# A change to a kernel

A Trainium2 kernel in Tile for eight cores. Each change is traced through the code before it is run; then its result is given, and at the end why.

## The inputs

From the reference program:

~~~python
D_MODEL = 1024
BATCH = 1
SEQ = 2048
DEPTH = 1
ATTN_HEADS = 4
ATTN_HEAD_DIM = 64
ATTN_V_DIM = 2 * ATTN_HEAD_DIM
ATTN_WIDTH = ATTN_HEADS * ATTN_V_DIM
QK_COLS = ATTN_HEADS * 2 * ATTN_HEAD_DIM
Q_BLOCK = 128
CONV_CHANNELS = D_MODEL // 2
CONV_WIDTH = 31
N_BRANCHES = 2
IN_COLS = 2 * QK_COLS + ATTN_WIDTH + 2 * CONV_CHANNELS + N_BRANCHES * D_MODEL
N_GROUPS = 4
EXPERTS_PER_GROUP = 8
N_EXPERTS = N_GROUPS * EXPERTS_PER_GROUP
EXPERT_FF = D_MODEL // 2
TOP_K = 2
MOE_BLOCK = 128
PLE_DIM = 256
EPS = 1e-6
kernel_name = "hybrid_diffattn_conformer_hmoe_block"
~~~

## The kernel

This version passes the check below. Parts that the changes do not touch are left out, as marked.

~~~python
import contextlib
import concourse.bass as bass
import concourse.tile as tile
from concourse import mybir
BF = mybir.dt.bfloat16
F16 = mybir.dt.float16
F32 = mybir.dt.float32
I32 = mybir.dt.int32
ALU = mybir.AluOpType
AF = mybir.ActivationFunctionType
AX = mybir.AxisListType
RG = [list(range(8))]
EPS = 1e-6
BIG = 1.0e30
NBMAX = 11
NBFAST = 5
# ... lines 17 to 20 left out
def kernel(tc, ins, outs):
    nc = tc.nc
    V, S, G, T, SY = nc.vector, nc.scalar, nc.gpsimd, nc.tensor, nc.sync
    st = contextlib.ExitStack()
    def dbg(name, ap):
        if DBG is not None:
            DBG(tc, name, ap)
    def pool(name, bufs=1, side=None):
        return st.enter_context(tc.sbuf_pool(name=name, bufs=bufs, side=side))
    P = pool("persist", side="left")
    small = pool("small", bufs=2, side="left")
    mm_pool = st.enter_context(tc.psum_pool(name="mm", bufs=2))
    def mm(shape, dt=F32, tag="mm"):
        return mm_pool.tile(shape, dt, name=tag, tag=tag)
    x_in = ins["x"]
    w_in = ins["w_in"][0].rearrange("(k p) n -> p k n", p=128)
    pid_sy = SY.partition_id()
# ... lines 38 to 41 left out
    ident_h = P.tile([128, 128], F16, name="ident_h")
    ident_b = P.tile([128, 128], BF, name="ident_b")
    for t_ in (ident_h, ident_b):
        G.memset(t_[:], 0.0)
        G.affine_select(out=t_[:], in_=t_[:], pattern=[[-1, 128]], compare_op=ALU.not_equal, fill=1.0, base=0, channel_multiplier=1)
    mask_q = P.tile([128, 128], BF, name="mask_q")
    G.memset(mask_q[:], 0.0)
    G.affine_select(out=mask_q[:], in_=mask_q[:], pattern=[[-1, 128]], compare_op=ALU.is_ge, fill=-BIG, base=0, channel_multiplier=1)
    mask_k = P.tile([128, 128], BF, name="mask_k")
    G.memset(mask_k[:], 0.0)
    G.affine_select(out=mask_k[:], in_=mask_k[:], pattern=[[1, 128]], compare_op=ALU.is_ge, fill=-BIG, base=0, channel_multiplier=-1)
# ... lines 53 to 58 left out
    G.affine_select(out=tri[:], in_=tri[:], pattern=[[-1, 128]], compare_op=ALU.is_ge, fill=1.0, base=0, channel_multiplier=1)
# ... lines 60 to 74 left out
    V.tensor_scalar(out=hmask[:], in0=iota8[:, bass.ds(pid_v, 1)], scalar1=1.0, scalar2=None, op0=ALU.min)
    def rsqrt(src, n, where=None):
        where = where or small
# ... lines 78 to 80 left out
        V.tensor_scalar(out=ti[:], in0=src.bitcast(I32), scalar1=1, scalar2=None, op0=ALU.arith_shift_right)
        V.tensor_scalar(out=y[:].bitcast(I32), in0=ti[:], scalar1=-1.0, scalar2=float(0x5F3759DF), op0=ALU.mult, op1=ALU.add)
        for _ in range(2):
# ... lines 84 to 88 left out
    def mean_rstd(ss, n, inv):
        v = small.tile([128, n], F32, name="mr", tag=f"mr{n}")
        V.tensor_scalar(out=v[:], in0=ss, scalar1=inv, scalar2=EPS, op0=ALU.mult, op1=ALU.add)
        return rsqrt(v[:], n)
    def col_load(name, src, n):
        t_ = P.tile([128, n], BF, name=name + "_b")
        SY.dma_start(out=t_[:], in_=src)
        f = P.tile([128, n], F32, name=name)
        V.tensor_copy(out=f[:], in_=t_[:])
        return f
    def opened(name, bufs=1, side="right"):
        es = contextlib.ExitStack()
        return es, es.enter_context(tc.sbuf_pool(name=name, bufs=bufs, side=side))
    As, A = opened("a")
    LWs, LW = opened("lw")
    Ks, K_ = opened("kq")
    AWs, AW = opened("aw", bufs=2)
    E2s, E2 = opened("e2")
    E3s, E3 = opened("e3")
    E1s, E1 = opened("e1")
    xo = P.tile([128, 2, 1024], BF, name="xo")
    xh = E2.tile([128, 1024], BF, name="xh")
    SY.dma_start(out=xo[:], in_=x_in[0].rearrange("(b s p) d -> p s b d", b=2, p=128)[:, bass.ds(pid_sy, 1), :, :].rearrange("p s b d -> p (s b) d"))
    g_mix = col_load("g_mix", ins["norm_mix"][0].rearrange("(k p) -> p k", p=128), 8)
    SY.dma_start(out=xh[0:32, :], in_=x_in[0][bass.ds(halo_sy, 32), :])
    SY.dma_start(out=xh[32:64, :], in_=x_in[0][bass.ds(pid_sy * 128 + 992, 32), :])
    wqkv = E1.tile([128, 8, 1536], BF, name="wqkv")
    for j in (2, 0, 1):
        for q in range(2):
            SY.dma_start(out=wqkv[:, 4 * q : 4 * q + 4, 512 * j : 512 * j + 512], in_=w_in[:, 4 * q : 4 * q + 4, 512 * j : 512 * j + 512])
    w_c = LW.tile([128, 8, 1024], BF, name="w_c", tag="wbig")
    for q in range(4):
        SY.dma_start(out=w_c[:, 2 * q : 2 * q + 2, :], in_=w_in[:, 2 * q : 2 * q + 2, 1536:2560])
# ... lines 122 to 124 left out
    for b in range(2):
        G.memset(VV[b][:, :, 128:129], 1.0)
    aG = [A.tile([128, 8, 128], F16, name=f"aG{b}") for b in range(2)]
    wAll = [P.tile([128, 8, 32], F16, name=f"wAll{b}") for b in range(2)]
    tAll = [nc.dram_tensor(f"tAll{b}", [1024, 1024], F16) for b in range(2)]
    recv = [nc.dram_tensor(f"recv{b}", [1024, 1024], BF) for b in range(2)]
    yd = [nc.dram_tensor(f"yd{b}", [1024, 1024], BF) for b in range(2)]
    oAll = [nc.dram_tensor(f"oAll{b}", [1024, 1024], BF) for b in range(2)]
    CCs = contextlib.ExitStack()
    cc = CCs.enter_context(tc.collective(replica_groups=RG, shared_outs=[t_[:] for t_ in QA + KA + VV + aG + wAll] + [t_[:, :] for t_ in tAll + recv + oAll], sems=12))
    sems = list(cc.sems)
    def exchange(dst, src, acq, **pat):
        sm = sems.pop(0)
        inc = cc.remote_dma_broadcast_einops(dst, src, remote_sem=sm, **pat)
        cc.wait_inc(sm, inc, acquire=[acq])
    gqb = P.tile([128, 2, 2, 64], BF, name="gqb")
    SY.dma_start(out=gqb[:, 0], in_=ins["q_norm"][0:1].to_broadcast([128, 2, 64]))
    SY.dma_start(out=gqb[:, 1], in_=ins["k_norm"][0:1].to_broadcast([128, 2, 64]))
    gqk = P.tile([128, 2, 64], F32, name="gqk")
    V.scalar_tensor_tensor(out=gqk[:], in0=gqb[:, 0], scalar=0.125, in1=gqb[:, 1], op0=ALU.mult, op1=ALU.mult)
    uP = E2.tile([128, 2, 8, 128], F16, name="uP")
    uH = E2.tile([128, 8, 64], F16, name="uH")
    xg = E1.tile([128, 2, 2, 8, 128], F16, name="xg")
    rq = P.tile([128, 2], F32, name="rq")
    eq = P.tile([128, 2], F32, name="eq")
    gb8 = g_mix[:].unsqueeze(2)
    for b in (0, 1, 2):
        pp = 64 if b == 2 else 128
        src = xh[0:64, :] if b == 2 else xo[:, b, :]
# ... lines 154 to 160 stand in the diff
        if b < 2:
            u = E1.tile([128, 1024], F16, name="u", tag="u", bufs=2)
            r2 = small.tile([128, 2], F32, name="r2", tag="r2")
            V.tensor_scalar(out=r2[:, 1:2].bitcast(I32), in0=ms[:].bitcast(I32), scalar1=1, scalar2=None, op0=ALU.arith_shift_right)
            V.tensor_scalar(out=r2[:, 0:1].bitcast(I32), in0=r2[:, 1:2].bitcast(I32), scalar1=-1.0, scalar2=float(0x5F3759DF), op0=ALU.mult, op1=ALU.add)
            V.tensor_scalar(out=r2[:, 0:1].bitcast(I32), in0=r2[:, 0:1].bitcast(I32), scalar1=0x7F800000, scalar2=None, op0=ALU.bitwise_and)
            V.tensor_scalar(out=u[:], in0=src, scalar1=r2[:, 0:1], scalar2=None, op0=ALU.mult)
            pt = mm([128, 8, 128], F16)
            for k in range(8):
                T.transpose(pt[:, k, :], in_=u[:, k * 128 : (k + 1) * 128], identity=ident_h[:])
            V.tensor_tensor(out=xg[:, b, 0], in0=pt[:], in1=gb8.to_broadcast([128, 8, 128]), op=ALU.mult)
            x32 = E1.tile([128, 8, 128], F32, name="x32", tag="x32")
            V.tensor_tensor(out=x32[:], in0=pt[:], in1=gb8.to_broadcast([128, 8, 128]), op=ALU.mult)
# ... lines 174 to 181 left out
        u = E1.tile([128, 1024], F16, name="u", tag="u", bufs=2)
        V.tensor_scalar(out=u[0:pp, :], in0=src, scalar1=r[0:pp, :], scalar2=None, op0=ALU.mult)
        pt = mm([128, 8, 128], F16)
        for k in range(8):
            T.transpose(pt[:, k, 0:pp], in_=u[0:pp, k * 128 : (k + 1) * 128], identity=ident_h[0:pp, 0:pp])
        dst = uH if b == 2 else uP[:, b]
        V.tensor_tensor(out=dst[:], in0=pt[:, :, 0:pp], in1=gb8.to_broadcast([128, 8, pp]), op=ALU.mult)
    for b in range(2):
        raw = E1.tile([128, 2, 8, 64], F32, name="raw", tag="raw")
        for c in (2, 0, 1):
            pv = mm([128, 512], tag="s2" if c == 2 else "s1")
            nl = 1 if c == 2 else 2
            for l in range(nl):
                for k in range(8):
                    T.matmul(pv[:], lhsT=xg[:, b, l, k, :], rhs=wqkv[:, k, c * 512 : (c + 1) * 512], start=(l == 0 and k == 0), stop=(l == nl - 1 and k == 7))
            if c < 2:
                S.activation(out=raw[:, c], in_=pv[:].rearrange("p (s d) -> p s d", d=64), func=AF.Copy)
            else:
                vs = E1.tile([128, 4, 2, 128], F16, name="vs", tag="vs")
                for m in range(2):
                    S.activation(out=vs[:, :, m, :], in_=pv[:].rearrange("p (h v) -> p h v", h=4), func=AF.Copy, scale=rq[:, b : b + 1])
        sq = E1.tile([128, 16, 64], F16, name="sq", tag="sq")
        rawf = raw[:].rearrange("p c s d -> p (c s) d")
        S.activation(out=sq[:], in_=rawf, func=AF.Square, scale=0.25)
        ssq = small.tile([128, 16], F32, name="ssq", tag="ssq")
        V.tensor_reduce(out=ssq[:], in_=sq[:], axis=AX.X, op=ALU.add)
        V.tensor_scalar(out=ssq[:], in0=ssq[:], scalar1=0.25, scalar2=eq[:, b : b + 1], op0=ALU.mult, op1=ALU.add)
        rs = rsqrt(ssq[:], 16)
        V.tensor_tensor(out=rawf, in0=rawf, in1=rs[:].unsqueeze(2).to_broadcast([128, 16, 64]), op=ALU.mult)
# ... lines 211 to 213 left out
        V.tensor_tensor(out=rq_, in0=rq_, in1=gqk[:].rearrange("p m d -> p (m d)").unsqueeze(1).to_broadcast([128, 4, 128]), op=ALU.mult)
        V.tensor_copy(out=t1[:, :, 0, :], in_=raw[:, 0])
        S.activation(out=t1[:, :, 1, :], in_=raw[:, 1], func=AF.Copy)
        S.activation(out=t2[:, :, 0, :], in_=raw[:, 1], func=AF.Copy)
        V.tensor_tensor(out=t2[:, :, 1, :], in0=raw[:, 0], in1=t1[:, :, 0, :], op=ALU.subtract)
# ... lines 219 to 222 left out
        for tsrc, f in ((t1, f1), (t2, f2)):
            pt = mm([128, 8, 128], F16, tag="acc")
            for j in range(8):
                T.transpose(pt[:, j, :], in_=tsrc[:, j].rearrange("p m d -> p (m d)"), identity=ident_h[:])
            if f is f1:
                V.tensor_copy(out=f[:], in_=pt[:])
            else:
                S.activation(out=f[:], in_=pt[:], func=AF.Copy)
        sm = sems.pop(0)
        inc = 0
        for dst, src in (
            (QA[b][0:64], f1[0:64]),
            (KA[b][64:128], f1[64:128]),
            (KA[b][0:64], f2[0:64]),
            (QA[b][64:128], f2[64:128]),
            (VV[b][:, :, 0:128], vs[:].rearrange("p h m v -> p (h m) v")),
        ):
            inc += cc.remote_dma_broadcast_einops(dst, src, remote_sem=sm, rearrange="R p S f -> S p R f")
        cc.wait_inc(sm, inc, acquire=[QA[b][:], KA[b][:], VV[b][:]])
# ... lines 242 to 248 stand in the diff
    for j, n in enumerate(("lambda_q1", "lambda_k1", "lambda_q2", "lambda_k2")):
        SY.dma_start(out=lamv[:, j, :], in_=ins[n][0:1, :].to_broadcast([128, 64]))
    lprod = P.tile([128, 2, 64], F32, name="lprod")
    V.tensor_tensor(out=lprod[:], in0=lamv[:, 0::2, :], in1=lamv[:, 1::2, :], op=ALU.mult)
    lsum = P.tile([128, 2], F32, name="lsum")
    V.tensor_reduce(out=lsum[:], in_=lprod[:], axis=AX.X, op=ALU.add)
    S.activation(out=lsum[:], in_=lsum[:], func=AF.Exp)
    nlam = P.tile([128, 1], F32, name="nlam")
    V.tensor_tensor(out=nlam[:], in0=lsum[:, 1:2], in1=lsum[:, 0:1], op=ALU.subtract)
    V.tensor_scalar(out=nlam[:], in0=nlam[:], scalar1=-0.2, scalar2=None, op0=ALU.add)
    m65 = [P.tile([128, 4, 65], F16, name=f"m65_{j}") for j in range(4)]
    for j in range(4):
        G.memset(m65[j][:], 0.0)
    aS = [AW.tile([128, 8, 128], F16, name=f"aS{b}", bufs=1) for b in range(2)]
    def keys(j, n):
        return KA[j // 8][:, j % 8 : j % 8 + n, :]
    def attn_max(b, g):
        mt = m65[2 * b + g]
        mx = AW.tile([128, 4, 4], F32, name="mx", tag="mx")
        for e in range(4):
            i = 4 * g + e
            chunks = [(4 * c, min(4, 8 * b + i + 1 - 4 * c)) for c in range((8 * b + i + 4) // 4)]
            for ch, (j, nb) in enumerate(chunks):
                n = nb * 128
                last = ch == len(chunks) - 1
                ps = mm([128, 512], tag="s1")
                T.matmul(ps[:, 0:n], lhsT=QA[b][:, i, :], rhs=keys(j, nb), start=True, stop=not last)
                if last:
                    T.matmul(ps[:, n - 128 : n], lhsT=ident_b[:], rhs=mask_q[:], start=False, stop=True)
                V.tensor_reduce(out=mx[:, e, ch : ch + 1], in_=ps[:, 0:n], axis=AX.X, op=ALU.max)
            V.tensor_reduce(out=mt[:, e, 64:65], in_=mx[:, e, 0 : len(chunks)], axis=AX.X, op=ALU.max, negate=True)
        pm = mm([128, 4, 128], F16, tag="s1")
        for e in range(4):
            T.transpose(pm[0:65, e, :], in_=mt[:, e, :], identity=ident_h[:])
        V.tensor_copy(out=QA[b][64:65, 4 * g : 4 * g + 4, :], in_=pm[64:65])
    def attn_out(b, g):
        acc = [mm([128, 2, 132], tag="acc") for _ in range(2)]
        for kb in range(8 * b + 4 * g + 4):
# ... lines 287 to 289 left out
            p2 = mm([128, 512], tag="s2")
            T.matmul(p2[:, 0:n], lhsT=keys(kb, 1), rhs=QA[b][:, 4 * g + e0 : 4 * g + 4, :], start=True, stop=not diag)
            if diag:
                T.matmul(p2[:, 0:128], lhsT=ident_b[:], rhs=mask_k[:], start=False, stop=True)
            pT = AW.tile([128, 512], F16, name="pT", tag="pT", bufs=3)
            S.activation(out=pT[:, 0:n], in_=p2[:, 0:n], func=AF.Exp, bias=lns[:])
            for e in range(e0, 4):
                T.matmul(acc[e // 2][:, e % 2, 0:129], lhsT=pT[:, (e - e0) * 128 : (e - e0 + 1) * 128], rhs=VV[kb // 8][:, kb % 8, 0:129], start=(kb == 0 and e % 2 == 0), stop=(kb == 8 * b + 4 * g + e), skip_group_check=True)
        for a in range(2):
            rl = AW.tile([128, 2, 1], F32, name="rl", tag="rl")
            V.reciprocal(out=rl[:], in_=acc[a][:, :, 128:129])
            V.tensor_tensor(out=aS[b][:, 4 * g + 2 * a : 4 * g + 2 * a + 2, :], in0=acc[a][:, :, 0:128], in1=rl[:].to_broadcast([128, 2, 128]), op=ALU.mult)
    def attention(b):
# ... lines 303 to 311 stand in the diff
    SY.dma_start(out=cw[:], in_=ins["conv_w"][0])
    cwT = E2.tile([128, 4, 31], F32, name="cwT")
    for ct in range(4):
        pt = mm([128, 32], BF)
        T.transpose(pt[:, 0:31], in_=cw[:, ct * 128 : (ct + 1) * 128], identity=ident_b[0:31, 0:31])
        V.tensor_copy(out=cwT[:, ct, :], in_=pt[:, 0:31])
    bci = col_load("bci", ins["b_conv_in"][0].rearrange("(k p) -> p k", p=128), 8)
    V.tensor_scalar(out=bci[:, 4:8], in0=bci[:, 4:8], scalar1=0.5, scalar2=None, op0=ALU.mult)
    cvb = col_load("cvb", ins["conv_b"][0].rearrange("(k p) -> p k", p=128), 4)
    clg = col_load("clg", ins["conv_ln_g"][0].rearrange("(k p) -> p k", p=128), 4)
    clb = col_load("clb", ins["conv_ln_b"][0].rearrange("(k p) -> p k", p=128), 4)
    V.tensor_scalar(out=clg[:], in0=clg[:], scalar1=0.5, scalar2=None, op0=ALU.mult)
    V.tensor_scalar(out=clb[:], in0=clb[:], scalar1=0.5, scalar2=None, op0=ALU.mult)
    bco = col_load("bco", ins["b_conv_out"][0].rearrange("(k p) -> p k", p=128), 8)
    bg = col_load("bg", ins["b_gate"][0].rearrange("(k p) -> p k", p=128), 16)
    V.tensor_scalar(out=bg[:], in0=bg[:], scalar1=0.5, scalar2=None, op0=ALU.mult)
    cT = E2.tile([128, 4, 2, 160], F16, name="cT")
    for ct in range(4):
        pa = mm([128, 2, 160])
        pg = mm([128, 2, 160])
        for ps, c0 in ((pg, 512 + ct * 128), (pa, ct * 128)):
            for k in range(8):
                T.matmul(ps[:, :, 32:160], lhsT=w_c[:, k, c0 : c0 + 128], rhs=uP[:, :, k, :], start=(k == 0), stop=(k == 7))
            for k in range(8):
                T.matmul(ps[:, :, 0:32], lhsT=w_c[:, k, c0 : c0 + 128], rhs=uH[:, k, :], start=(k == 0), stop=(k == 7))
        th = E3.tile([128, 2, 160], F32, name="th", tag="th", bufs=2)
        S.activation(out=th[:], in_=pg[:], func=AF.Tanh, scale=0.5, bias=bci[:, 4 + ct : 5 + ct])
# ... lines 339 to 371 stand in the diff
        for j0, nj in ((0, 8), (8, 8), (16, 8), (24, 7)):
            dg = E2.tile([128, 8, 128], BF, name="dg", tag="dg", bufs=5)
            (V if (j0 // 8) % 2 else G).tensor_tensor(
                out=dg[:, 0:nj, :],
                in0=ident_b[:].unsqueeze(1).to_broadcast([128, nj, 128]),
                in1=cwT[:, ct, j0 : j0 + nj].unsqueeze(2).to_broadcast([128, nj, 128]),
                op=ALU.mult,
            )
            for j in range(j0, j0 + nj):
                T.matmul(pc[:], lhsT=dg[:, j - j0, :], rhs=cT[:, ct, :, 2 + j : 130 + j], start=(j == 0), stop=(j == 30))
        S.activation(out=cv[:, 0, ct, :], in_=pc[:], func=AF.Identity, bias=cvb[:, ct : ct + 1])
        V.tensor_tensor(out=cv[:, 1, ct, :], in0=cv[:, 0, ct, :], in1=cv[:, 0, ct, :], op=ALU.mult)
    pst = mm([128, 2, 256])
    for ct in range(4):
        T.matmul(pst[:, 0, :], lhsT=ones_ln[:], rhs=cv[:, 0, ct, :], start=(ct == 0), stop=(ct == 3))
    for ct in range(4):
        T.matmul(pst[:, 1, :], lhsT=ones_ln[:], rhs=cv[:, 1, ct, :], start=(ct == 0), stop=(ct == 3))
    mu = E4.tile([128, 2, 256], F32, name="mu")
    V.tensor_copy(out=mu[:], in_=pst[:])
    var = E4.tile([128, 256], F32, name="var")
    V.tensor_tensor(out=var[:], in0=mu[:, 0, :], in1=mu[:, 0, :], op=ALU.mult)
    V.tensor_tensor(out=var[:], in0=mu[:, 1, :], in1=var[:], op=ALU.subtract)
    V.tensor_scalar(out=var[:], in0=var[:], scalar1=0.0, scalar2=EPS, op0=ALU.max, op1=ALU.add)
    rv_ = rsqrt(var[:], 256, E4)
    xn = E4.tile([128, 4, 256], F32, name="xn")
    V.tensor_tensor(out=xn[:], in0=cv[:, 0], in1=mu[:, 0, :].unsqueeze(1).to_broadcast([128, 4, 256]), op=ALU.subtract)
    V.tensor_tensor(out=xn[:], in0=xn[:], in1=rv_[:].unsqueeze(1).to_broadcast([128, 4, 256]), op=ALU.mult)
    c2 = cv[:, 0]
    for ct in range(4):
        th = E4.tile([128, 256], F32, name="th2", tag="th2", bufs=2)
        V.tensor_scalar(out=xn[:, ct, :], in0=xn[:, ct, :], scalar1=clg[:, ct : ct + 1], scalar2=clb[:, ct : ct + 1], op0=ALU.mult, op1=ALU.add)
# ... lines 403 to 408 stand in the diff
        for k in range(4):
# ... lines 410 to 424 stand in the diff
        SY.dma_start(out=t_[:], in_=src.to_broadcast([128, 1024]))
        return t_
    gffn = bcast_load("gffn", ins["norm_ffn"][0:1, :])
    gple = bcast_load("gple", ins["norm_ple"][0:1, :])
    wr = P.tile([128, 8, 36], BF, name="wr")
    SY.dma_start(out=wr[:, :, 0:4], in_=ins["w_router_group"][0].rearrange("(k p) n -> p k n", p=128))
    SY.dma_start(out=wr[:, :, 4:36], in_=ins["w_router_expert"][0].rearrange("(k p) n -> p k n", p=128))
    br = P.tile([1, 36], BF, name="br")
    SY.dma_start(out=br[:, 0:4], in_=ins["b_router_group"][0:1, :])
# ... lines 434 to 440 stand in the diff
    def row_T(src, dst):
        pt = mm([128, 8, 128], F16)
        for k in range(8):
            T.transpose(pt[:, k, :], in_=src[:, k * 128 : (k + 1) * 128], identity=ident_h[:])
        V.tensor_copy(out=dst, in_=pt[:])
    def rt(shape, name, dt=F32):
        return R_.tile(shape, dt, name=name, tag=name)
    def route_half(bsel):
        bb = slice(bsel, bsel + 1)
        gl = L[:, bb, 0:4]
        el = L[:, bb, 4:36].rearrange("p b (g e) -> p b g e", g=4)
        gmax = rt([128, 1, 1], "gmax")
        V.tensor_reduce(out=gmax[:], in_=gl, axis=AX.X, op=ALU.max)
        gmask = rt([128, 1, 4], "gmask")
        V.tensor_tensor(out=gmask[:], in0=gl, in1=gmax[:].to_broadcast([128, 1, 4]), op=ALU.is_equal)
        gs = rt([128, 1, 4], "gs")
        V.tensor_tensor(out=gs[:], in0=gl, in1=gmax[:].to_broadcast([128, 1, 4]), op=ALU.subtract)
        S.activation(out=gs[:], in_=gs[:], func=AF.Exp)
        gsum = rt([128, 1, 1], "gsum")
        V.tensor_reduce(out=gsum[:], in_=gs[:], axis=AX.X, op=ALU.add)
        V.reciprocal(out=gsum[:], in_=gsum[:])
        em = rt([128, 1, 4, 8], "em")
        V.tensor_tensor(out=em[:], in0=el, in1=gmask[:].unsqueeze(3).to_broadcast([128, 1, 4, 8]), op=ALU.mult)
        e8 = rt([128, 1, 8], "e8")
        V.tensor_reduce(out=e8[:], in_=em[:].rearrange("p b g e -> p b e g"), axis=AX.X, op=ALU.add)
        m1 = rt([128, 1, 1], "m1")
        V.tensor_reduce(out=m1[:], in_=e8[:], axis=AX.X, op=ALU.max)
        k1 = rt([128, 1, 2, 8], "k1")
        V.tensor_tensor(out=k1[:, :, 0, :], in0=e8[:], in1=m1[:].to_broadcast([128, 1, 8]), op=ALU.is_equal)
        e9 = rt([128, 1, 8], "e9")
        V.scalar_tensor_tensor(out=e9[:], in0=k1[:, :, 0, :], scalar=-BIG, in1=e8[:], op0=ALU.mult, op1=ALU.add)
        m2 = rt([128, 1, 1], "m2")
        V.tensor_reduce(out=m2[:], in_=e9[:], axis=AX.X, op=ALU.max)
        V.tensor_tensor(out=k1[:, :, 1, :], in0=e9[:], in1=m2[:].to_broadcast([128, 1, 8]), op=ALU.is_equal)
        wgt = rt([128, 1, 2], "wgt")
        V.tensor_tensor(out=wgt[:, :, 1:2], in0=m2[:], in1=m1[:], op=ALU.subtract)
        S.activation(out=wgt[:, :, 1:2], in_=wgt[:, :, 1:2], func=AF.Exp)
        V.tensor_scalar(out=wgt[:, :, 0:1], in0=wgt[:, :, 1:2], scalar1=1.0, scalar2=None, op0=ALU.add)
        V.reciprocal(out=wgt[:, :, 0:1], in_=wgt[:, :, 0:1])
        V.tensor_tensor(out=wgt[:, :, 0:1], in0=wgt[:, :, 0:1], in1=gsum[:], op=ALU.mult)
        V.tensor_tensor(out=wgt[:, :, 1:2], in0=wgt[:, :, 1:2], in1=wgt[:, :, 0:1], op=ALU.mult)
        w8 = rt([128, 1, 2, 8], "w8")
        V.tensor_tensor(out=w8[:], in0=k1[:], in1=wgt[:].unsqueeze(3).to_broadcast([128, 1, 2, 8]), op=ALU.mult)
        ws = rt([128, 1, 8], "ws")
        V.tensor_tensor(out=ws[:], in0=w8[:, :, 0, :], in1=w8[:, :, 1, :], op=ALU.add)
        for b in range(1):
            V.tensor_tensor(out=w32[:, bsel], in0=ws[:, b, :].unsqueeze(1).to_broadcast([128, 4, 8]), in1=gmask[:, b, :].unsqueeze(2).to_broadcast([128, 4, 8]), op=ALU.mult)
        cidx = rt([128, 1, 2, 8], "cidx")
        for b in range(1):
            V.tensor_tensor(out=cidx[:, b], in0=k1[:, b], in1=iota8[:].unsqueeze(1).to_broadcast([128, 2, 8]), op=ALU.mult)
        cs = rt([128, 1, 2], "cs")
        V.tensor_reduce(out=cs[:], in_=cidx[:], axis=AX.X, op=ALU.add)
        ridf = rt([128, 1, 2], "ridf")
        V.scalar_tensor_tensor(out=ridf[:], in0=cs[:], scalar=128.0, in1=partb[:, 0:1].unsqueeze(2).to_broadcast([128, 1, 2]), op0=ALU.mult, op1=ALU.add)
        V.tensor_copy(out=rid[:, bb], in_=ridf[:])
    h = P.tile([128, 2, 1024], F32, name="h")
    L = P.tile([128, 2, 36], F32, name="L")
    w32 = P.tile([128, 2, 4, 8], F16, name="w32")
# ... lines 499 to 520 stand in the diff
            for d in range(4):
                for k in range(4):
                    T.matmul(pa[:, d, :], lhsT=w_ao[:, k, (4 * q + d) * 128 : (4 * q + d + 1) * 128], rhs=aT[:, k, :], start=(k == 0), stop=(k == 3))
            ma = RW.tile([128, 4, 128], F32, name="ma", tag="ma")
            V.tensor_tensor(out=ma[:], in0=pa[:], in1=gta[:, 4 * q : 4 * q + 4, bs], op=ALU.mult)
            V.tensor_tensor(out=mT[:, 4 * q : 4 * q + 4, :], in0=ma[:], in1=mb[:, 4 * q : 4 * q + 4, bs], op=ALU.add)
        for n in range(2):
            ph = mm([128, 512])
            for k in range(8):
                T.matmul(ph[:], lhsT=mT[:, k, :], rhs=w_o[:, k, n * 512 : (n + 1) * 512], start=(k == 0), stop=(k == 7))
            V.scalar_tensor_tensor(out=h[:, b, n * 512 : (n + 1) * 512], in0=ph[:], scalar=0.5, in1=xo[:, b, n * 512 : (n + 1) * 512], op0=ALU.mult, op1=ALU.add)
        tt = RW.tile([128, 1024], F16, name="tt", tag="tt")
        norm_row(h[:, b, :], gffn, tt[:])
        exchange(tAll[b][:, :].rearrange("(r p) d -> p r d", r=8), tt[:], tAll[b][:, :], repeat="R p d -> S p R d")
        tT = RW.tile([128, 8, 128], F16, name="tT", tag="tT")
        row_T(tt, tT[:])
        pl = mm([128, 36])
        for k in range(8):
            T.matmul(pl[:], lhsT=tT[:, k, :], rhs=wr[:, k, :], start=(k == 0), stop=False)
        T.matmul(pl[:], lhsT=onesrow[:], rhs=br[:], start=False, stop=True)
# ... lines 541 to 558 stand in the diff
        wsel = wsel_[:]
        hit = rt([128, 4, 8], "hit", F16)
        V.tensor_scalar(out=hit[:], in0=wsel.rearrange("p t g -> p g t"), scalar1=0.0, scalar2=None, op0=ALU.is_gt)
        pw = mm([128, 2, 32])
        T.matmul(pw[:, 0, :], lhsT=tri[:], rhs=hit[:].rearrange("p g t -> p (g t)"), start=True, stop=True)
        T.matmul(pw[:, 1, :], lhsT=ones_f[:], rhs=hit[:].rearrange("p g t -> p (g t)"), start=True, stop=True)
        tot = rt([128, 32], "tot")
        V.tensor_copy(out=tot[:], in_=pw[:, 1, :])
# ... lines 567 to 569 left out
        V.tensor_tensor_scan(out=cum[:], data0=zer[:], data1=tot[:], initial=0.0, op0=ALU.mult, op1=ALU.add)
        pos = rt([128, 4, 8], "pos")
        posf = pos[:].rearrange("p g t -> p (g t)")
        V.tensor_tensor(out=posf, in0=cum[:], in1=tot[:], op=ALU.subtract)
        V.tensor_tensor(out=posf, in0=posf, in1=pw[:, 0, :], op=ALU.add)
# ... lines 575 to 577 left out
        V.tensor_copy(out=cbeg[:, 1:4], in_=cend[:, 0:3])
        cnt = rt([128, 4], "cnt")
        V.tensor_tensor(out=cnt[:], in0=cend, in1=cbeg[:], op=ALU.subtract)
        cnti = rt([128, 4], "cnti", I32)
        V.tensor_scalar(out=cnti[:], in0=cnt[:], scalar1=127.0, scalar2=None, op0=ALU.add)
        V.tensor_scalar(out=cnti[:], in0=cnti[:], scalar1=7, scalar2=None, op0=ALU.arith_shift_right)
        nblk = rt([128, 4], "nblk")
        V.tensor_copy(out=nblk[:], in_=cnti[:])
        eblk = rt([128, 4], "eblk")
        V.tensor_tensor_scan(out=eblk[:], data0=zer[:, 0:4], data1=nblk[:], initial=0.0, op0=ALU.mult, op1=ALU.add)
        off = rt([128, 4], "off")
        V.tensor_tensor(out=off[:], in0=eblk[:], in1=nblk[:], op=ALU.subtract)
        V.scalar_tensor_tensor(out=off[:], in0=off[:], scalar=128.0, in1=cbeg[:], op0=ALU.mult, op1=ALU.subtract)
        V.tensor_tensor(out=pos[:], in0=pos[:], in1=off[:].unsqueeze(2).to_broadcast([128, 4, 8]), op=ALU.add)
        V.scalar_tensor_tensor(out=pos[:], in0=pos[:], scalar=1.0, in1=hit[:], op0=ALU.add, op1=ALU.mult)
        p16 = rt([128, 8], "p16")
        V.tensor_reduce(out=p16[:], in_=pos[:].rearrange("p g t -> p t g"), axis=AX.X, op=ALU.add)
        pi = rt([128, 2, 8], "pi", I32)
        V.tensor_scalar(out=pi[:, 0, :], in0=p16[:], scalar1=-1.0, scalar2=None, op0=ALU.add)
        V.tensor_scalar(out=pi[:, 1, :], in0=pi[:, 0, :], scalar1=7, scalar2=None, op0=ALU.arith_shift_right)
        V.tensor_scalar(out=pi[:, 0, :], in0=pi[:, 0, :], scalar1=127, scalar2=None, op0=ALU.bitwise_and)
        lo = rt([128, 8], "lo", F16)
        V.tensor_copy(out=lo[:], in_=pi[:, 0, :])
        hi = rt([128, 8], "hi")
        V.tensor_copy(out=hi[:], in_=pi[:, 1, :])
        oh = rt([128, 8, 128], "oh", F16)
        V.tensor_tensor(out=oh[:], in0=iota128[:].unsqueeze(1).to_broadcast([128, 8, 128]), in1=lo[:].unsqueeze(2).to_broadcast([128, 8, 128]), op=ALU.is_equal)
        wv = rt([128, 8], "wv")
        V.tensor_reduce(out=wv[:], in_=wsel, axis=AX.X, op=ALU.add)
        ohh = rt([128, 8, NBMAX], "ohh")
        V.tensor_tensor(out=ohh[:], in0=iota_nb[:].unsqueeze(1).to_broadcast([128, 8, NBMAX]), in1=hi[:].unsqueeze(2).to_broadcast([128, 8, NBMAX]), op=ALU.is_equal)
        vals = rt([128, 8, 2, NBMAX], "vals", F16)
        V.tensor_tensor(out=vals[:, :, 0, :], in0=ohh[:], in1=tokid[:].unsqueeze(2).to_broadcast([128, 8, NBMAX]), op=ALU.mult)
        V.tensor_tensor(out=vals[:, :, 1, :], in0=ohh[:], in1=wv[:].unsqueeze(2).to_broadcast([128, 8, NBMAX]), op=ALU.mult)
        pidx = mm([128, 2, NBMAX])
        for t_ in range(8):
            T.matmul(pidx[:], lhsT=oh[:, t_, :], rhs=vals[:, t_, :, :], start=(t_ == 0), stop=(t_ == 7))
        wsl = P.tile([128, NBMAX], F32, name=f"wsl{b}")
        V.tensor_copy(out=wsl[:], in_=pidx[:, 1, :])
        gidx = P.tile([128, NBMAX], I32, name=f"gidx{b}")
        V.tensor_copy(out=gidx[:], in_=pidx[:, 0, :])
        sidf = rt([128, NBMAX], "sidf")
        V.tensor_scalar(out=sidf[:], in0=wsl[:], scalar1=0.0, scalar2=8192.0, op0=ALU.is_equal, op1=ALU.mult)
        V.tensor_tensor(out=sidf[:], in0=sidf[:], in1=pidx[:, 0, :], op=ALU.add)
        sidx = P.tile([128, NBMAX], I32, name=f"sidx{b}")
        V.tensor_copy(out=sidx[:], in_=sidf[:])
        eg = rt([128, 3, NBMAX], "eg")
        V.tensor_tensor(out=eg[:], in0=iota_nb[:].unsqueeze(1).to_broadcast([128, 3, NBMAX]), in1=eblk[:, 0:3].unsqueeze(2).to_broadcast([128, 3, NBMAX]), op=ALU.is_ge)
        egs = rt([128, NBMAX], "egs")
        V.tensor_reduce(out=egs[:], in_=eg[:].rearrange("p g n -> p n g"), axis=AX.X, op=ALU.add)
        ctl = P.tile([128, NBMAX + 1], I32, name=f"ctl{b}")
# ... lines 629 to 637 stand in the diff
        for k in range(8):
            T.transpose(pt[:, k, :], in_=xs[:, k * 128 : (k + 1) * 128], identity=ident_h[:])
        V.tensor_copy(out=xT[:], in_=pt[:])
        pa = mm([128, 512], tag="s1")
        for k in range(8):
            T.matmul(pa[:], lhsT=xT[:, k, :], rhs=W1[:, bass.ds(ev * 8 + k, 1), :], start=(k == 0), stop=(k == 7))
        pb = mm([128, 512], tag="s1")
        for k in range(8):
            T.matmul(pb[:], lhsT=xT[:, k, :], rhs=W3[:, bass.ds(ev * 8 + k, 1), :], start=(k == 0), stop=(k == 7))
        sa = MP.tile([128, 512], F16, name="sa", tag="sa")
        S.activation(out=sa[:], in_=pa[:], func=AF.Silu)
        hd = MP.tile([128, 512], F16, name="hd", tag="hd")
        V.tensor_tensor(out=hd[:], in0=pb[:], in1=sa[:], op=ALU.mult)
        ph = mm([128, 4, 128], F16, tag="acc")
        for k in range(4):
            T.transpose(ph[:, k, :], in_=hd[:, k * 128 : (k + 1) * 128], identity=ident_h[:])
        hT = MP.tile([128, 4, 128], F16, name="hT", tag="hT")
        V.tensor_copy(out=hT[:], in_=ph[:])
        ys = MP.tile([128, 1024], BF, name="ys", tag="ys")
        for n in range(2):
            py = mm([128, 512], tag="s2")
            for k in range(4):
# ... lines 660 to 672 stand in the diff
        for c in range(2):
# ... lines 674 to 680 stand in the diff
        ob = PL2.tile([128, 1024], BF, name="ob", tag="ob")
        for n in range(2):
            ns = slice(n * 512, (n + 1) * 512)
            pz = mm([128, 512])
            T.matmul(pz[:], lhsT=onesrow[:], rhs=bpg[:, ns], start=True, stop=False)
            for k in range(8):
                T.matmul(pz[:], lhsT=hnT[:, k, :], rhs=wpg[:, k, ns], start=False, stop=(k == 7))
            gz = PL2.tile([128, 512], F32, name="gz", tag="gz")
            S.activation(out=gz[:], in_=pz[:], func=AF.Tanh, scale=0.5)
            V.tensor_scalar(out=gz[:], in0=gz[:], scalar1=0.5, scalar2=0.5, op0=ALU.mult, op1=ALU.add)
            V.tensor_tensor(out=gz[:], in0=gz[:], in1=pp[:, b, ns], op=ALU.mult)
            V.tensor_tensor(out=ob[:, ns], in0=gz[:], in1=h[:, b, ns], op=ALU.add)
# ... lines 693 to 728 stand in the diff
    PL2s.close()
    PL1s.close()
    MPs.close()
    LWs.close()
    As.close()
    Rs.close()
    MW2s.close()
    MWs.close()
    st.close()
~~~

## The check

Each version is built for the chip and then run in the instruction-level simulator with its race detector on. The run must end, and the outputs must be finite and agree with the reference within bounds. A version can fail by a data race, a semaphore race, a deadlock, NaN or inf, wrong values, a read of memory that it has not written, or a refusal by the build. The simulator fills memory that was never written with NaN and refuses most reads of bytes that still belong to an earlier tile. Tile gives a tile its slot at its first write; tiles of one tag take their slots in the order in which the code first writes them, while other ready work may be reordered; a deadlock over slots is found when the kernel is built.

## Change 1, to the kernel above

~~~diff
--- before.py
+++ after.py
@@ -154,7 +154,7 @@
         ss = small.tile([128, 1], F32, name="ss", tag="ss")
         if b == 2:
             V.memset(ss[:], 1.0)
-        junk = small.tile([128, 1024], F16, name="junk", tag="junk")
+        junk = small.tile([128, 1024], F16, name="junk", tag="junk", bufs=1)
         S.activation(out=junk[0:pp, :], in_=src, func=AF.Square, accum_out=ss[0:pp, :])
         ms = small.tile([128, 1], F32, name="ms", tag="ms")
         V.tensor_scalar(out=ms[:], in0=ss[:], scalar1=1.0 / 1024, scalar2=EPS, op0=ALU.mult, op1=ALU.add)
@@ -242,7 +242,6 @@
     E1s.close()
     MWs, MW = opened("mw", side="left")
     W1 = MW.tile([128, 32, 512], BF, name="W1")
-    W3 = MW.tile([128, 32, 512], BF, name="W3")
     subg = col_load("subg", ins["subln"][0].rearrange("(d o) -> d o", o=1), 1)
     V.tensor_scalar(out=subg[:], in0=subg[:], scalar1=0.8, scalar2=None, op0=ALU.mult)
     lamv = P.tile([128, 4, 64], BF, name="lamv")
@@ -303,9 +302,28 @@
         attn_out(b, 0)
         attn_out(b, 1)
         exchange(aG[b][:], aS[b][:], aG[b][:], rearrange="R p S f -> S p R f")
+    aTs = {}
+    def row_pre(b):
+        aGv = aG[b][:].rearrange("p (h m) v -> p h m v", m=2)
+        ad = AW.tile([128, 4, 128], F32, name="ad", tag="ad", bufs=1)
+        V.scalar_tensor_tensor(out=ad[:], in0=aGv[:, :, 1, :], scalar=nlam[:], in1=aGv[:, :, 0, :], op0=ALU.mult, op1=ALU.add)
+        asq = AW.tile([128, 4, 128], F32, name="asq", tag="asq", bufs=1)
+        S.activation(out=asq[:], in_=ad[:], func=AF.Square)
+        s4 = AW.tile([128, 4], F32, name="s4", tag="s4")
+        V.tensor_reduce(out=s4[:], in_=asq[:], axis=AX.X, op=ALU.add)
+        r4 = mean_rstd(s4[:], 4, 1.0 / 128)
+        ah = AW.tile([128, 4, 128], F16, name="ah", tag="ah", bufs=1)
+        V.tensor_tensor(out=ah[:], in0=ad[:], in1=r4[:].unsqueeze(2).to_broadcast([128, 4, 128]), op=ALU.mult)
+        pt = mm([128, 4, 128], F16, tag="acc")
+        for k in range(4):
+            T.transpose(pt[:, k, :], in_=ah[:, k, :], identity=ident_h[:])
+        aT = A.tile([128, 4, 128], F16, name=f"aT{b}")
+        V.tensor_scalar(out=aT[:], in0=pt[:], scalar1=subg[:], scalar2=None, op0=ALU.mult)
+        aTs[b] = aT
     attn_max(0, 0)
     attn_max(0, 1)
     attention(0)
+    row_pre(0)
     attn_max(1, 0)
     attn_max(1, 1)
     cw = E2.tile([31, 512], BF, name="cw")
@@ -339,33 +357,7 @@
         V.tensor_scalar(out=th[:], in0=th[:], scalar1=0.5, scalar2=0.5, op0=ALU.mult, op1=ALU.add)
         V.scalar_tensor_tensor(out=cT[:, ct], in0=pa[:], scalar=bci[:, ct : ct + 1], in1=th[:], op0=ALU.add, op1=ALU.mult)
     V.tensor_scalar(out=cT[:, :, 0, 0:32], in0=cT[:, :, 0, 0:32], scalar1=hmask[:], scalar2=None, op0=ALU.mult)
-    w_co = E2.tile([128, 4, 1024], BF, name="w_co")
-    gta = A.tile([128, 8, 256], F16, name="gta")
-    gtb = E2.tile([128, 8, 256], F16, name="gtb")
-    for gc in range(8):
-        wg = E3.tile([128, 8, 256], BF, name="wg", tag="wg", bufs=4)
-        SY.dma_start(out=wg[:], in_=w_in[:, :, 2560 + gc * 256 : 2816 + gc * 256])
-        for j in range(2):
-            pg = mm([128, 256])
-            for k in range(8):
-                T.matmul(pg[:], lhsT=wg[:, k, j * 128 : (j + 1) * 128], rhs=uP[:, :, k, :], start=(k == 0), stop=(k == 7))
-            i = gc * 2 + j
-            S.activation(out=(gta if i < 8 else gtb)[:, i % 8, :], in_=pg[:], func=AF.Tanh, scale=0.5, bias=bg[:, i : i + 1])
-    SY.dma_start(out=w_co[:], in_=ins["w_conv_out"][0].rearrange("(k p) n -> p k n", p=128))
-    for g_ in (gta, gtb):
-        V.tensor_scalar(out=g_[:], in0=g_[:], scalar1=1.0, scalar2=None, op0=ALU.add)
-    E3s.close()
     E4s, E4 = opened("e4")
-    w_ao = LW.tile([128, 4, 1024], BF, name="w_ao", tag="wmid")
-    w_o = LW.tile([128, 8, 1024], BF, name="w_o", tag="wbig")
-    SY.dma_start(out=w_ao[:], in_=ins["w_attn_out"][0].rearrange("(k p) n -> p k n", p=128))
-    SY.dma_start(out=w_o[:], in_=ins["w_o"][0].rearrange("(k p) n -> p k n", p=128))
-    def expert_load(dst, name, n):
-        for e in range(4):
-            pid_e = SY.snap(pid_sy + 8 * e)
-            SY.dma_start(out=dst[:, e * n : e * n + n, :], in_=ins[name][0].rearrange("e (k p) n -> p e k n", p=128)[:, bass.ds(pid_e, 1)].rearrange("p e k n -> p (e k) n"))
-    expert_load(W1, "w1", 8)
-    expert_load(W3, "w3", 8)
     cv = E4.tile([128, 2, 4, 256], F16, name="cv")
     for ct in range(4):
         pc = mm([128, 256])
@@ -403,6 +395,35 @@
         S.activation(out=th[:], in_=xn[:, ct, :], func=AF.Tanh)
         V.scalar_tensor_tensor(out=c2[:, ct, :], in0=th[:], scalar=1.0, in1=xn[:, ct, :], op0=ALU.add, op1=ALU.mult)
     dbg("c2", c2)
+    w_co = E2.tile([128, 4, 1024], BF, name="w_co")
+    gta = A.tile([128, 8, 256], F16, name="gta")
+    gtb = E2.tile([128, 8, 256], F16, name="gtb")
+    for gc in range(8):
+        wg = E3.tile([128, 8, 256], BF, name="wg", tag="wg", bufs=4)
+        SY.dma_start(out=wg[:], in_=w_in[:, :, 2560 + gc * 256 : 2816 + gc * 256])
+        for j in range(2):
+            pg = mm([128, 256])
+            for k in range(8):
+                T.matmul(pg[:], lhsT=wg[:, k, j * 128 : (j + 1) * 128], rhs=uP[:, :, k, :], start=(k == 0), stop=(k == 7))
+            i = gc * 2 + j
+            S.activation(out=(gta if i < 8 else gtb)[:, i % 8, :], in_=pg[:], func=AF.Tanh, scale=0.5, bias=bg[:, i : i + 1])
+    SY.dma_start(out=w_co[:], in_=ins["w_conv_out"][0].rearrange("(k p) n -> p k n", p=128))
+    for g_ in (gta, gtb):
+        V.tensor_scalar(out=g_[:], in0=g_[:], scalar1=1.0, scalar2=None, op0=ALU.add)
+    w_ao = LW.tile([128, 4, 1024], BF, name="w_ao", tag="wmid")
+    w_o = LW.tile([128, 8, 1024], BF, name="w_o", tag="wbig")
+    SY.dma_start(out=w_ao[:], in_=ins["w_attn_out"][0].rearrange("(k p) n -> p k n", p=128))
+    SY.dma_start(out=w_o[:], in_=ins["w_o"][0].rearrange("(k p) n -> p k n", p=128))
+    def expert_load(dst, name, n):
+        for e in range(4):
+            pid_e = SY.snap(pid_sy + 8 * e)
+            SY.dma_start(out=dst[:, e * n : e * n + n, :], in_=ins[name][0].rearrange("e (k p) n -> p e k n", p=128)[:, bass.ds(pid_e, 1)].rearrange("p e k n -> p (e k) n"))
+    expert_load(W1, "w1", 8)
+    zt = E2.tile([128, 1024], BF, name="zt")
+    V.memset(zt[:], 0.0)
+    for b in range(2):
+        for z in range(8):
+            SY.dma_start(out=yd[b][z * 128 : (z + 1) * 128, :], in_=zt[:])
     mb = A.tile([128, 8, 256], F16, name="mb")
     for d in range(8):
         pb = mm([128, 256])
@@ -410,15 +431,13 @@
             T.matmul(pb[:], lhsT=w_co[:, k, d * 128 : (d + 1) * 128], rhs=c2[:, k, :], start=(k == 0), stop=(k == 3))
         V.scalar_tensor_tensor(out=mb[:, d, :], in0=pb[:], scalar=bco[:, d : d + 1], in1=gtb[:, d, :], op0=ALU.add, op1=ALU.mult)
     E4s.close()
+    E3s.close()
     E2s.close()
     MW2s, MW2 = opened("mw2", side="left")
+    W3 = MW2.tile([128, 32, 512], BF, name="W3")
     W2 = MW2.tile([128, 16, 1024], BF, name="W2")
+    expert_load(W3, "w3", 8)
     expert_load(W2, "w2", 4)
-    zt = P.tile([128, 1024], BF, name="zt")
-    V.memset(zt[:], 0.0)
-    for b in range(2):
-        for z in range(8):
-            SY.dma_start(out=yd[b][z * 128 : (z + 1) * 128, :], in_=zt[:])
     Rs, R_ = opened("route", side="left")
     def bcast_load(name, src):
         t_ = P.tile([128, 1024], BF, name=name)
@@ -434,7 +453,7 @@
     SY.dma_start(out=br[:, 4:36], in_=ins["b_router_expert"][0:1, :])
     def norm_row(src, gain, dst):
         ss = small.tile([128, 1], F32, name="ss2", tag="ss")
-        junk = small.tile([128, 1024], F16, name="junk2", tag="junk")
+        junk = small.tile([128, 1024], F16, name="junk2", tag="junk", bufs=1)
         S.activation(out=junk[:], in_=src, func=AF.Square, accum_out=ss[:])
         r = mean_rstd(ss[:], 1, 1.0 / 1024)
         V.scalar_tensor_tensor(out=dst, in0=src, scalar=r[:], in1=gain[:], op0=ALU.mult, op1=ALU.mult)
@@ -499,22 +518,7 @@
     rid = P.tile([128, 2, 2], I32, name="rid")
     def row_stage(b, RW):
         bs = slice(b * 128, (b + 1) * 128)
-        aGv = aG[b][:].rearrange("p (h m) v -> p h m v", m=2)
-        ad = RW.tile([128, 4, 128], F32, name="ad", tag="ad")
-        V.scalar_tensor_tensor(out=ad[:], in0=aGv[:, :, 1, :], scalar=nlam[:], in1=aGv[:, :, 0, :], op0=ALU.mult, op1=ALU.add)
-        asq = RW.tile([128, 4, 128], F32, name="asq", tag="asq")
-        S.activation(out=asq[:], in_=ad[:], func=AF.Square)
-        s4 = RW.tile([128, 4], F32, name="s4", tag="s4")
-        V.tensor_reduce(out=s4[:], in_=asq[:], axis=AX.X, op=ALU.add)
-        r4 = mean_rstd(s4[:], 4, 1.0 / 128)
-        ah = RW.tile([128, 4, 128], F16, name="ah", tag="ah")
-        V.tensor_tensor(out=ah[:], in0=ad[:], in1=r4[:].unsqueeze(2).to_broadcast([128, 4, 128]), op=ALU.mult)
-        pt = mm([128, 4, 128], F16)
-        for k in range(4):
-            T.transpose(pt[:, k, :], in_=ah[:, k, :], identity=ident_h[:])
-        aT = RW.tile([128, 4, 128], F16, name="aT", tag="aT")
-        V.tensor_scalar(out=aT[:], in0=pt[:], scalar1=subg[:], scalar2=None, op0=ALU.mult)
-        dbg(f"aT{b}", aT[:])
+        aT = aTs[b]
         mT = RW.tile([128, 8, 128], F16, name="mT", tag="mT")
         for q in range(2):
             pa = mm([128, 4, 128])
@@ -541,18 +545,6 @@
         V.tensor_copy(out=L[:, b, :], in_=pl[:])
         route_half(b)
         exchange(wAll[b][:], w32[:, b].rearrange("p g e -> p (g e)"), wAll[b][:], repeat="R p f -> S p R f")
-    RW0s, RW0 = opened("rw0")
-    row_stage(0, RW0)
-    RW0s.close()
-    attention(1)
-    AWs.close()
-    Ks.close()
-    MPs, MP = opened("mp", bufs=2)
-    RW1s, RW1 = opened("rw1")
-    row_stage(1, RW1)
-    RW1s.close()
-    dbg("h", h[:])
-    dbg("L", L[:])
     def index(b):
         wsel_ = rt([128, 8, 4], "wsel")
         V.tensor_copy(out=wsel_[:], in_=wAll[b][:].rearrange("p r (g e) -> p (r g) e", e=8)[:, :, bass.ds(pid_v, 1)].rearrange("p (r g) o -> p r (g o)", g=4))
@@ -629,9 +621,26 @@
         V.tensor_copy(out=ctl[:, 0:NBMAX], in_=egs[:])
         V.tensor_copy(out=ctl[:, NBMAX : NBMAX + 1], in_=eblk[:, 3:4])
         return gidx, wsl, sidx, ctl
-    def block(b, j, gidx, wsl, sidx, ctl):
-        xs = MP.tile([128, 1024], F16, name="xs", tag="xs")
-        G.indirect_dma_start(out=xs[:], out_offset=None, in_=tAll[b][:, :], in_offset=bass.IndirectOffsetOnAxis(ap=gidx[:, j : j + 1], axis=0))
+    RW0s, RW0 = opened("rw0")
+    row_stage(0, RW0)
+    RW0s.close()
+    ix0 = index(0)
+    attention(1)
+    row_pre(1)
+    AWs.close()
+    Ks.close()
+    MPs, MP = opened("mp", bufs=2)
+    RW1s, RW1 = opened("rw1")
+    row_stage(1, RW1)
+    RW1s.close()
+    dbg("h", h[:])
+    dbg("L", L[:])
+    def gather(b, j, ix, tag="xs", bufs=3):
+        xs = MP.tile([128, 1024], F16, name="xs", tag=tag, bufs=bufs)
+        G.indirect_dma_start(out=xs[:], out_offset=None, in_=tAll[b][:, :], in_offset=bass.IndirectOffsetOnAxis(ap=ix[0][:, j : j + 1], axis=0))
+        return xs
+    def block(b, j, xs, ix):
+        _, wsl, sidx, ctl = ix
         ev = T.value_load(ctl[0:1, j : j + 1], min_val=0, max_val=3)
         xT = MP.tile([128, 8, 128], F16, name="xT", tag="xT")
         pt = mm([128, 8, 128], F16, tag="acc")
@@ -660,13 +669,10 @@
                 T.matmul(py[:], lhsT=hT[:, k, :], rhs=W2[:, bass.ds(ev * 4 + k, 1), n * 512 : (n + 1) * 512], start=(k == 0), stop=(k == 3))
             S.activation(out=ys[:, n * 512 : (n + 1) * 512], in_=py[:], func=AF.Copy, scale=wsl[:, j : j + 1])
         G.indirect_dma_start(out=yd[b][:, :], out_offset=bass.IndirectOffsetOnAxis(ap=sidx[:, j : j + 1], axis=0), in_=ys[:], in_offset=None, bounds_check=1023, oob_is_err=False)
-    def experts(b, ix):
-        nbt = nc.values_load(ix[3][0:1, NBMAX : NBMAX + 1], min_val=0, max_val=NBMAX)
-        for j in range(NBFAST):
-            block(b, j, *ix)
+    def overflow(b, ix, nbt):
         with tc.If(nbt > NBFAST):
             for j in range(NBFAST, NBMAX):
-                block(b, j, *ix)
+                block(b, j, gather(b, j, ix, "xs_f", 1), ix)
         exchange(recv[b][:, :].rearrange("(R a) d -> R a d", R=8), yd[b][:, :].rearrange("(S a) d -> S a d", S=8), recv[b][:, :], rearrange="R S a d -> S R a d")
     def ple(b, PL2):
         yg = PL2.tile([128, 2, 1024], BF, name="yg", tag="yg")
@@ -674,7 +680,7 @@
             G.indirect_dma_start(out=yg[:, c, :], out_offset=None, in_=recv[b][:, :], in_offset=bass.IndirectOffsetOnAxis(ap=rid[:, b, c : c + 1], axis=0))
         for c in range(2):
             V.tensor_tensor(out=h[:, b, :], in0=h[:, b, :], in1=yg[:, c, :], op=ALU.add)
-        hn = PL2.tile([128, 1024], F16, name="hn", tag="hn")
+        hn = MP.tile([128, 1024], F16, name="hn", tag="xs_f", bufs=1)
         norm_row(h[:, b, :], gple, hn[:])
         hnT = PL2.tile([128, 8, 128], F16, name="hnT", tag="hnT")
         row_T(hn, hnT[:])
@@ -693,36 +699,47 @@
         exchange(oAll[b][:, :].rearrange("(r p) d -> p r d", r=8), ob[:], oAll[b][:, :], repeat="R p d -> S p R d")
         for q in range(4):
             (SY if q % 2 == 0 else S).dma_start(out=outs[0][0][b * 1024 + q * 256 : b * 1024 + q * 256 + 256, :], in_=oAll[b][q * 256 : q * 256 + 256, :])
-    ix0 = index(0)
     ix1 = index(1)
-    experts(0, ix0)
-    wpg = LW.tile([128, 8, 1024], BF, name="wpg", tag="wbig")
-    V.tensor_copy(out=wpg[:, 0, 0:1], in_=wAll[1][:, 0, 0:1])
-    SY.dma_start(out=wpg[:], in_=ins["w_ple_gate"][0].rearrange("(k p) n -> p k n", p=128))
-    wpp = LW.tile([128, 4, 1024], BF, name="wpp", tag="wmid")
-    V.tensor_copy(out=wpp[:, 0, 0:1], in_=wAll[1][:, 0, 0:1])
-    SY.dma_start(out=wpp[:, 0:2, :], in_=ins["w_ple_proj"][0].rearrange("(k p) n -> p k n", p=128))
-    PL1s, PL1 = opened("ple1")
-    bpg = PL1.tile([1, 1024], BF, name="bpg")
-    SY.dma_start(out=bpg[:], in_=ins["b_ple_gate"][0:1, :])
-    pown = PL1.tile([128, 2, 256], BF, name="pown")
-    SY.dma_start(out=pown[:], in_=ins["p"][0, 0].rearrange("(b s p) d -> p s b d", b=2, p=128)[:, bass.ds(pid_sy, 1)].rearrange("p s b d -> p (s b) d"))
-    pT_ = PL1.tile([128, 2, 256], BF, name="pT_")
-    for k in range(2):
-        pt = mm([128, 256], BF)
-        for b in range(2):
-            T.transpose(pt[:, b * 128 : (b + 1) * 128], in_=pown[:, b, k * 128 : (k + 1) * 128], identity=ident_b[:])
-        V.tensor_copy(out=pT_[:, k, :], in_=pt[:])
-    pp = PL1.tile([128, 2, 1024], BF, name="pp")
-    for b in range(2):
-        for n in range(2):
-            pq = mm([128, 512])
+    ixs = (ix0, ix1)
+    todo = [(b, j) for b in range(2) for j in range(NBFAST)]
+    nbts = [nc.values_load(ix[3][0:1, NBMAX : NBMAX + 1], min_val=0, max_val=NBMAX) for ix in ixs]
+    ready = {}
+    PL2s = None
+    for n, (b, j) in enumerate(todo):
+        for f in todo[n : n + 3]:
+            if f not in ready:
+                ready[f] = gather(*f, ixs[f[0]])
+        block(b, j, ready[(b, j)], ixs[b])
+        if (b, j) == (1, 0):
+            overflow(0, ix0, nbts[0])
+            wpg = LW.tile([128, 8, 1024], BF, name="wpg", tag="wbig")
+            V.tensor_copy(out=wpg[:, 0, 0:1], in_=wAll[1][:, 0, 0:1])
+            SY.dma_start(out=wpg[:], in_=ins["w_ple_gate"][0].rearrange("(k p) n -> p k n", p=128))
+            wpp = LW.tile([128, 4, 1024], BF, name="wpp", tag="wmid")
+            V.tensor_copy(out=wpp[:, 0, 0:1], in_=wAll[1][:, 0, 0:1])
+            SY.dma_start(out=wpp[:, 0:2, :], in_=ins["w_ple_proj"][0].rearrange("(k p) n -> p k n", p=128))
+            PL1s, PL1 = opened("ple1")
+            bpg = PL1.tile([1, 1024], BF, name="bpg")
+            SY.dma_start(out=bpg[:], in_=ins["b_ple_gate"][0:1, :])
+            pown = PL1.tile([128, 2, 256], BF, name="pown")
+            SY.dma_start(out=pown[:], in_=ins["p"][0, 0].rearrange("(b s p) d -> p s b d", b=2, p=128)[:, bass.ds(pid_sy, 1)].rearrange("p s b d -> p (s b) d"))
+            pT_ = PL1.tile([128, 2, 256], BF, name="pT_")
             for k in range(2):
-                T.matmul(pq[:], lhsT=pT_[:, k, b * 128 : (b + 1) * 128], rhs=wpp[:, k, n * 512 : (n + 1) * 512], start=(k == 0), stop=(k == 1))
-            S.activation(out=pp[:, b, n * 512 : (n + 1) * 512], in_=pq[:], func=AF.Copy)
-    experts(1, ix1)
-    PL2s, PL2 = opened("ple2")
-    ple(0, PL2)
+                pt = mm([128, 256], BF)
+                for b in range(2):
+                    T.transpose(pt[:, b * 128 : (b + 1) * 128], in_=pown[:, b, k * 128 : (k + 1) * 128], identity=ident_b[:])
+                V.tensor_copy(out=pT_[:, k, :], in_=pt[:])
+            pp = PL1.tile([128, 2, 1024], BF, name="pp")
+            for b in range(2):
+                for n in range(2):
+                    pq = mm([128, 512])
+                    for k in range(2):
+                        T.matmul(pq[:], lhsT=pT_[:, k, b * 128 : (b + 1) * 128], rhs=wpp[:, k, n * 512 : (n + 1) * 512], start=(k == 0), stop=(k == 1))
+                    S.activation(out=pp[:, b, n * 512 : (n + 1) * 512], in_=pq[:], func=AF.Copy)
+            PL2s, PL2 = opened("ple2")
+        if (b, j) == (1, 3):
+            ple(0, PL2)
+    overflow(1, ix1, nbts[1])
     ple(1, PL2)
     CCs.close()
     dbg("h2", h[:])
~~~

### Trace

1. Hunks in order.
   - `junk`: tag `junk` in `small` goes to `bufs=1` at its first site.
   - W3 leaves pool MW.
   - New `row_pre(b)`: tiles `ad`, `asq`, `ah`, `s4` in AW, `aT{b}` in A, one PSUM tile of tag `acc`. `row_pre(0)` follows `attention(0)`.
   - The gate loop (E3 `wg`, `gta`, `gtb`), `w_co`, `w_ao`, `w_o`, `expert_load` and the W1 load move behind the convolution; `zt` moves from P to E2; `E3s.close()` moves behind `E4s.close()`.
   - W3 is made in MW2 and loaded there.
   - `norm_row` has the second `junk` site.
   - `row_stage` reads `aTs[b]`.
   - `index(0)` runs before `attention(1)`; `row_pre(1)` runs before `AWs.close()`.
   - `gather`, `block` and `overflow` split `experts`; tags `xs` (3) and `xs_f` (1); `hn` takes tag `xs_f`.
   - The final loop interleaves both halves, with PL1, PL2 and `ple(0)` inside.

2. `junk` with one buffer. Can its slot deadlock? Each tile is written by one `S.activation(out=junk..., accum_out=ss...)` and read by nothing printed. Its release depends on that one instruction, so the next write follows it on the same engine. Both sites give `bufs=1`. Closed.

3. `row_pre` operands. `nlam` and `subg` are written above the definition. `aG[0]` is filled by the exchange at the end of `attention(0)`, which ends in `cc.wait_inc(..., acquire=[acq])` with `aG[b][:]`; the read in `V.scalar_tensor_tensor(out=ad[:], in0=aGv[:, :, 1, :]...)` comes after it. All of these tiles are in SBUF except `pt`, which is [128,4,128] F16, 1024 bytes, inside a 2 KiB bank. The transposes write F16 from F16 with unit step and even runs, and VectorE reads `pt` with no second PSUM tensor. Legal.

4. PSUM tags: `mm`, `s1`, `s2`, `acc`, two buffers each, 8 banks. Does `acc` cycle? In `attention(0)`, `attn_out(0, 1)` fills both slots and frees them by its two `V.tensor_tensor` reads into `aS`. The exchange needs `aS`, then `pt` takes a slot and frees it at the `aT` write. `attn_out(1, 0)` comes later in code order. The chain is acc, aS, exchange, pt, acc again: forward only, and the same on all eight cores.

5. Is `aT` one slot for two live tiles? It has no explicit tag, and its names are `aT0` and `aT1`. `aG0` and `aG1` are created in the same way in pool A and are both live together as shared outputs, so names separate the slots here. `row_stage(0)` reads `aTs[0]` after `row_pre(0)`, and `row_stage(1)` reads `aTs[1]` after `row_pre(1)`; both keys exist.

6. Pool order on the right. Opened: A, LW, K_, AW, E2, E3, E1; E1 closes first; E4 opens above E3. Closing E4, E3, E2 is last in, first out. Then RW0 opens and closes, AW and K_ close, MP opens, RW1 opens and closes, PL1 and PL2 open. The end closes PL2, PL1, MP, LW, A. On the left MW, MW2, route close in reverse.

7. Space in the convolution phase. E3 and E4 now coexist. Printed E4 tiles: `cv` 4096, `mu` 2048, `var` 1024, `xn` 4096, `th2` 2 x 1024, about 13 KiB plus rsqrt temporaries. W3 removed from MW frees 32 x 512 x 2 = 32768 bytes there; `zt`, moved into E2, and about 7 KiB of `row_pre` tiles do not use that up. In the row phase W1, W2 and W3 are resident as before; AW gains about 5 KiB and A 2 KiB, while RW0 loses 6 KiB, P loses `zt` at 2 KiB and `small` loses a 2 KiB junk slot. In the expert phase A +2, MP +4, PL2 -2 or more, P -2, `small` -2 KiB: no growth. The full total cannot be formed, but the changes do not raise it.

8. Moved gates. `gtb` and `w_co` are written before `mb` uses them; `uP` is in E2, still open; `w_o` takes tag `wbig` after the last `w_c` read in the `cT` loop. `c2` lives in E4 until the `mb` matmuls, before `E4s.close()`. The `mm` tag's two slots go pc, pst, pg, pb in code order, each read before it is needed again. Closed.

9. W3 and `zt`. Could W3's load overwrite E2 bytes still in use? MW2 opens after the three closes, and Tile makes a slot's new writer wait for releases that depend on all accessors, the `zt` DMA reads included. The yd zeros precede every scatter into `yd[b]` in code; DRAM tensors are tracked for their later scatter. `block` reads W3 only after `expert_load(W3, "w3", 8)`.

10. `index(0)` early. It reads `wAll[0]`, whose exchange and wait end `row_stage(0)`. Its results `wsl0`, `gidx0`, `sidx0`, `ctl0` are in P, so `index(1)` reusing the `rt` tags does not clobber them. `route_half(1)` uses other `rt` tags on the printed lines. Lines 567 to 569 and 575 to 577 are left out; their order inside `index` does not change.

11. The gather loop. n=0: gathers (0,0), (0,1), (0,2) fill three slots; block (0,0) reads slot 0. n=1: (0,3) needs slot 0, freed by that block's transposes. n=3: (1,0) is gathered from `tAll[1]`, acquired in `row_stage(1)`. n=5: (1,2) is gathered, block (1,0) runs, then `overflow(0)`. Slots of (1,1) and (1,2) stay held through the If. Would the If need one? Inside it `gather(b, j, ix, "xs_f", 1)` uses another tag, so no. n=9: `todo[9:12]` holds only (1,4), already gathered.

12. Loop names. The nested `for b` and `for n` rebind names, but `(b, j) == (1, 0)` is already tested; b ends as 1 and j is 0, so the (1,3) test is false. `enumerate` resets n and b next trip. PL2 exists at (1,3).

13. Tag `xs_f`: six tiles in If 0, `hn` of `ple(0)`, six in If 1, `hn` of `ple(1)`. Each is finished by its own transposes before the next first write in code. `ple(0)` follows `overflow(0)`, whose exchange acquires `recv[0]`, and `pp`, `wpg`, `bpg` are written at (1,0).

14. Semaphores: pops are 2 for Q/K/V, 2 aG, 2 tAll, 2 wAll, 2 recv, 2 oAll: 12 of `sems=12`. No semaphore is reused, so no wait meets a foreign increment. Both `nbts` come from `ctl` tiles already written, and are held across the loop.

15. Weighing. No step reached a failure. The riskiest new access is the read of prefetched `xs` for (1,1) and (1,2) across the If of `overflow(0)`; the separate tag in `block(b, j, gather(b, j, ix, "xs_f", 1), ix)` closes it. Residual risk is space and register use at unseen totals. The forecast is a pass.

Verdict before the run: it passes the check (chance of passing: 79 in 100).

### Result

The version passed the check.

## Why change 1 passed

A near version deadlocked:

~~~text
concourse.bass_interp.DeadlockException: Deadlock detected!
Tile xs_2811 (needed by I-2810, BassTileConditionalBlock from kernel.py::673) is waiting for a slot of tag 'xs' (without tag= or offset=, a tile's tag is its name) of pool 'mp' (bufs=3); only 2 of that tag's slots are held (by xs_2672, xs_2741), but this control-flow block can't start until as many are free as its body uses.
If the tiles on a line above must be live at the same time, raise bufs= for their tag or give some of them another tag.
Core 0, ins I-3225, InstRemoteDMABroadcastHostgenTriggerAnt from kernel.py::138 deadlocked waiting for instruction I-3224, InstDMACopy from kernel.py::671 to complete in instruction I-3225
[cut]
~~~

From that version to this one:

~~~diff
--- before.py
+++ after.py
@@ -636,6 +636,6 @@
     dbg("h", h[:])
     dbg("L", L[:])
-    def gather(b, j, ix):
-        xs = MP.tile([128, 1024], F16, name="xs", tag="xs", bufs=3)
+    def gather(b, j, ix, tag="xs", bufs=3):
+        xs = MP.tile([128, 1024], F16, name="xs", tag=tag, bufs=bufs)
         G.indirect_dma_start(out=xs[:], out_offset=None, in_=tAll[b][:, :], in_offset=bass.IndirectOffsetOnAxis(ap=ix[0][:, j : j + 1], axis=0))
         return xs
@@ -673,5 +673,5 @@
         with tc.If(nbt > NBFAST):
             for j in range(NBFAST, NBMAX):
-                block(b, j, gather(b, j, ix), ix)
+                block(b, j, gather(b, j, ix, "xs_f", 1), ix)
         exchange(recv[b][:, :].rearrange("(R a) d -> R a d", R=8), yd[b][:, :].rearrange("(S a) d -> S a d", S=8), recv[b][:, :], rearrange="R S a d -> S R a d")
     def ple(b, PL2):
@@ -681,5 +681,5 @@
         for c in range(2):
             V.tensor_tensor(out=h[:, b, :], in0=h[:, b, :], in1=yg[:, c, :], op=ALU.add)
-        hn = PL2.tile([128, 1024], F16, name="hn", tag="hn")
+        hn = MP.tile([128, 1024], F16, name="hn", tag="xs_f", bufs=1)
         norm_row(h[:, b, :], gple, hn[:])
         hnT = PL2.tile([128, 8, 128], F16, name="hnT", tag="hnT")
~~~

The place most easily broken is the `tc.If` in `overflow(0, ix0, nbts[0])`, which stands after `block` for (1, 0). By then the loop has gathered `todo[5:8]`, so the `xs` tiles of (1, 1) and (1, 2) are live, and the blocks that read them come later in the code.

The near version called `gather(b, j, ix)` inside the If, on the same tag `xs` with `bufs=3`. Its message gives the deciding rule: a control-flow block cannot start until as many slots are free as its body uses. It reports two slots held, by `xs_2672` and `xs_2741`; by the code these are the tiles of (1, 1) and (1, 2), the only `xs` tiles gathered before the If and read after it. One of three slots was free and the block still could not start, so its six-tile body counted more than one. The holders' readers follow the If in code and write a `pt` of tag `acc`, a tag that the body's blocks also write and whose tiles are first written in code order, so neither side could proceed.

Here `block(b, j, gather(b, j, ix, "xs_f", 1), ix)` moves the body to tag `xs_f`, and `tag="xs", bufs=3` as defaults keep the prefetch on `xs`. The body then asks nothing of `xs`, and its six tiles pass in turn through one slot that no prefetched tile holds.

In the kernel before the change each block made its own `xs` and none was held across the If.

On a chip. No chip run of this version is shown, and a pass in the simulator leaves that open.

The trace in hindsight. The forecast was right. Step 11 decided it: it ran the loop to n=5, found the slots of (1,1) and (1,2) held through the If, and closed the question on the separate tag. The near run reports the same count, two held of three. Step 13's six tiles agree with `NBFAST` 5 and `NBMAX` 11, and step 14's 12 pops agree with `sems=12`. Step 7 could not form the full space total and step 15 left space and registers as doubts; the pass settles both for this build. Step 10 noted left-out lines of `index` and did not rest its finding on them.

To carry over. When gathers are prefetched across a `tc.If`, count the slots of each tag still held by tiles whose readers come after the If, and check that the If's body can get all the slots it uses of that tag from the rest. A separate tag for the body removes the shared count.
